# A change to a kernel

A Trainium2 kernel in raw Bass. Each change is traced through the code before it is run; then its result is given, and at the end why.

## The inputs

From the reference program:

~~~python
D_MODEL = 1024
BATCH = 1
SEQ = 256
DEPTH = 2
MLA_HEADS = 8
MLA_NOPE = 64
MLA_ROPE = 32
MLA_V = 64
Q_LORA = 384
KV_LORA = 256
ROPE_BASE = 10000.0
DSA_HEADS = 8
DSA_DIM = 64
IDX_HEADS = 8
IDX_DIM = 32
TOPK_MAX = 256
D_MIX = MLA_HEADS * MLA_V + DSA_HEADS * DSA_DIM
N_EXPERTS = 16
N_GROUPS = 4
EXPERTS_PER_GROUP = N_EXPERTS // N_GROUPS
TOP_K_EXPERTS = 2
GROUP_SCORE_K = 2
D_FF_EXPERT = 512
ALPHA = (2.0 * DEPTH) ** 0.25
BETA = (8.0 * DEPTH) ** -0.25
Q_BLOCK = 128
LN_EPS = 1e-5
RMS_EPS = 1e-6
SPLIT_SIZES = (Q_LORA, KV_LORA, MLA_ROPE, DSA_HEADS * DSA_DIM, DSA_DIM, DSA_DIM,
               IDX_HEADS * IDX_DIM, IDX_DIM, IDX_HEADS)
SPLIT_POINTS = tuple(int(v) for v in np.cumsum(SPLIT_SIZES)[:-1])
IN_COLS = int(sum(SPLIT_SIZES))
DSA_V_START = int(sum(SPLIT_SIZES[:5]))
N_A_LAYERS = DEPTH // 2
N_B_LAYERS = DEPTH - N_A_LAYERS
HG_HEADS = 8
HG_DIM = D_MODEL // HG_HEADS
HG_CHUNK = 32
SW_Q_HEADS = 16
SW_KV_HEADS = 4
SW_WINDOW = 128
REL_BUCKETS = 32
def setup_inputs(seed=0):
    out = dict(first_inputs(seed))
    for name, value in second_inputs(seed + 1).items():
        if name != "x":
            out[name + "_2"] = value
    return out
def setup_inputs(seed=0):
    import zlib
    import numpy as np
    out = dict(_drawn_inputs(seed))
    spreads = {}
    factors = {'q_norm_g': 8.0,
     'kv_norm_g': 8.0,
     'router_bias': 3.987,
     'hgrn_lb_logits_2': 4.801,
     'hgrn_gnorm_w_2': 30.892,
     'swa_sinks_2': 24.175,
     'rel_bias_2': 4.093,
     'ffn_conv_b_2': 8.0}
    for name, (base, spread) in spreads.items():
        noise = np.random.default_rng([zlib.crc32(name.encode()), seed]).standard_normal(out[name].shape)
        drawn = base * np.exp(spread * noise) if base else spread * noise
        out[name] = __import__('jax').numpy.asarray(drawn.astype(out[name].dtype))
    for name, factor in factors.items():
        out[name] = (out[name] * factor).astype(out[name].dtype)
    return out
~~~

## The kernel

This version passes the check below. Parts that the changes do not touch are left out, as marked.

~~~python
from contextlib import ExitStack
import numpy as np
import concourse.bass as bass
from concourse import mybir
from concourse.alu_op_type import AluOpType as ALU
F32 = mybir.dt.float32
F32R = mybir.dt.float32r
I32 = mybir.dt.int32
U32 = mybir.dt.uint32
ACT = mybir.ActivationFunctionType
AX = mybir.AxisListType
P = 128
T = 256
NT = T // P
D = 1024
KD = D // P
DEPTH = 2
# ... lines 18 to 21 left out
Q_LORA, KV_LORA, ROPE, HEADS, HD, IDX_HEADS, IDX_DIM = 384, 256, 32, 8, 64, 8, 32
# ... lines 23 to 39 left out
NK = sum(KEYS)
SLOPES = [2.0 ** (-8.0 * (h + 1) / HEADS) for h in range(HEADS)]
E, GROUPS, EPG, FF = 16, 4, 4, 512
CAP = 64
PAIRS = E // 2
MF = FF // P
HG_HEADS, HG_DIM = 8, 128
LEVELS = [1, 2, 4, 8, 16, 32, 64]
SWQ, SWKV, SWD = 16, 4, 64
# ... lines 49 to 53 left out
NSLOT = 12
EXTRA = 6
SLOT = 2048
RAW_SLOTS = 6
DOWN = GC // 2
# ... lines 59 to 64 left out
        self.place, self.before, self.step, self.turns = place, before, 0, 1
# ... lines 66 to 87 left out
def const_arrays():
    t = np.arange(T, dtype=np.float32)
    half = ROPE // 2
# ... lines 91 to 94 left out
    before = np.triu(np.ones((P, P), np.float32), 1)
# ... lines 96 to 131 left out
def plan():
    ring, banks = Ring(NSLOT + EXTRA), Ring(8)
    ring.size = RAW_SLOTS
# ... lines 135 to 139 left out
    def job(*name, bank=None):
        J[name] = banks.take(bank)
    plan_norm(job, 0, "in", False)
    job(0, "gains")
    for l in range(DEPTH):
# ... lines 145 to 150 left out
                  "q00", "q01", "q10", "q11", "krT", "kn0", "kn1", "kn2", "kn3", "v0", "v1", "qT0", "qT1", "qT2", "qT3"]:
            job(l, n)
        plan_heads(job, l, 2 * HEADS)
# ... lines 154 to 161 stand in the diff
                    load((l, f"{m}{e}{i}p{p}"), ("quarter_used", 2 * (PAIRS * l + p) + q + 1, 0) if q < 2 else (l, ("Hg", "Hu")[q - 2] + str(p)), places.pop(0))
            for i in range(2):
                for e in range(2):
# ... lines 165 to 171 stand in the diff
                job(l, f"Hu{p}", bank=3)
            if p:
                for n, b in (("M00", 7), ("M01", 5), ("M10", 6), ("M11", 3)):
                    job(l, f"{n}{p - 1}", bank=b)
            if p < PAIRS:
                job(l, f"A{p}", bank=4)
                for n in range(4 if p % 2 and p < PAIRS - 1 else 0):
                    job(l, f"G{p // 2 + 1}{n}", bank=n % 2)
                job(l, f"ST{p}", bank=7)
                job(l, f"Y0{p}", bank=5)
                job(l, f"Y1{p}", bank=6)
# ... lines 183 to 263 left out
def build(nc, io, out):
    W, J, freed, order = plan()
    with ExitStack() as ctx:
        def sb(name, shape, dt=F32):
            return ctx.enter_context(nc.sbuf_tensor(name, shape, dt))
        sems = {}
        def sem(name):
            if name not in sems:
                sems[name] = ctx.enter_context(nc.semaphore(name))
            return sems[name]
        bank_full = [sem(f"bank_full{b}") for b in range(8)]
        bank_free = [sem(f"bank_free{b}") for b in range(8)]
        slot_full = [sem(f"slot_full{s}") for s in range(NSLOT + EXTRA)]
        bank = [ctx.enter_context(nc.psum_tensor(f"bank{b}", [P, 512], F32)) for b in range(8)]
        slots = [sb(f"slot{s}", [P, SLOT]) for s in range(RAW_SLOTS)]
        with ExitStack() as first_block:
            slots += [first_block.enter_context(nc.sbuf_tensor(f"slot{s}", [P, SLOT], F32)) for s in range(RAW_SLOTS, NSLOT)]
# ... lines 281 to 284 left out
        x_tok = sb("x_tok", [P, NT, D])
        res = sb("res", [P, NT, D])
        with ExitStack() as routed:
            onehot, tok_high = (routed.enter_context(nc.sbuf_tensor(*n, F32R)) for n in (("onehot", [P, NT, E * CAP]), ("tok_high", [P, NT, D])))
# ... lines 289 to 291 left out
        ln_gb = sb("ln_gb", [P, 2, D])
# ... lines 293 to 295 left out
        tables = sb("tables", [P, (len(LEVELS) + 1) * P])
        causal, negdist, before = tables[:, 0:NK], tables[:, NK:2 * NK], tables[:, 2 * NK:2 * NK + P]
# ... lines 298 to 303 stand in the diff
        ln_mv = sb("ln_mv", [P, NT, 2])
        ln_std = sb("ln_std", [P, NT])
# ... lines 306 to 311 left out
        pos = sb("pos", [P, CAP])
# ... lines 313 to 326 left out
        rounds = sb("rounds", [P, DEPTH], I32)
        slot_gates = sb("slot_gates", [P, PAIRS])
# ... lines 329 to 334 left out
        hidden = [("xe", KD, 4 * CAP), ("silu", FF), ("act", FF), ("actT", MF, 2 * CAP)]
        with ExitStack() as expert_stage:
            def stage(name, shape, dt=F32R):
                return expert_stage.enter_context(nc.sbuf_tensor(name, shape, dt))
            stage("under_hidden", [P, sum(int(np.prod(n[1:])) for n in hidden)], F32)
            tok_low = stage("tok_low", [P, NT, D])
# ... lines 341 to 366 left out
        def spread(tokens, t):
            return tokens[:, t, :].rearrange("p (h q c) -> p h c q", h=2, c=4)
        def grouped(tokens, t):
            return tokens[:, t, :].rearrange("p (h c q) -> p h c q", h=2, c=4)
# ... lines 371 to 377 left out
        G = carve([("qT", 8, T), ("kraw", 2, T), ("kR", SWKV, T), ("v", NT, T), ("prob", 6, NK)])
# ... lines 379 to 388 left out
        def loaded(eng, name, i=None):
            u = W[name]
            v = 16 * (u.before + 1)
            eng.wait_ge(slot_full[u.place], v if i is None else v + i * (16 * u.step))
            return u
        def reuse(pe, name, i=None):
            u = J[name]
            if u.before > 0:
                pe.wait_ge(bank_free[u.place], at(u, i))
            return bank[u.place]
        def done(ins, name):
            ins.then_inc(bank_full[J[name].place], 1)
# ... lines 401 to 405 left out
        def evacuated(eng, name, i=None):
            eng.wait_ge(bank_free[J[name].place], at(J[name], i, 1))
        class Chain:
            def __init__(self, eng, name):
                self.eng, self.sem, self.n, self.base = eng, sem(name), 0, None
            def __call__(self, ins):
                self.n += 1
                ins.then_inc(self.sem, 1)
                self.eng.wait_ge(self.sem, self.n if self.base is None else self.base + self.n)
# ... lines 415 to 417 left out
        def more_rounds(eng, l):
            eng.wait_ge(sem("rounds_ready"), l + 1)
            return eng.value_load(rounds[0:1, l:l + 1], min_val=0, max_val=T // CAP - 1)
# ... lines 421 to 487 left out
        def _(sp):
            last, begun = {}, set()
            sp.dma_start(ident[:, :], io["c_ident"]).then_inc(sem("ident_in"), 16)
            for t in range(NT):
                sp.dma_start(x_tok[:, t, :], io["x"][0, P * t:P * (t + 1), :]).then_inc(sem(f"x_in{t}"), 16)
# ... lines 493 to 512 left out
            def overflow(l, body):
                n_rounds = more_rounds(sp, l)
                with sp.If(n_rounds > 0):
                    with sp.Fori(0, n_rounds) as r:
                        with sp.Fori(0, PAIRS) as p:
                            sp.wait_ge(over(l, "added"), r * PAIRS + p + 1)
                            for name in body:
                                for src, k, n in w_src(name, p):
                                    sp.dma_start(slot(W[name], k, n), rows_of(name, src, k)).then_inc(over(l, "loaded"), 16)
                    sp.wait_ge(over(l, "done"), 1)
# ... lines 523 to 535 left out
            for t in range(NT):
                sp.wait_ge(sem("ln_done"), norms - NT + t + 1)
                sp.dma_start(out[0, P * t:P * (t + 1), :], x_tok[:, t, :]).then_inc(sem("stored"), 16)
            sp.wait_ge(sem("stored"), 16 * NT)
        @block.gpsimd
        def _(pool):
            pool.memset(ones[:, :], 1.0).then_inc(sem("pool_set"), 1)
            pool.memset(eps[:, 0:1], LN_EPS).then_inc(sem("pool_set"), 1)
            pool.memset(eps[:, 1:2], RMS_EPS).then_inc(sem("pool_set"), 1)
# ... lines 545 to 549 left out
            def norm_rows(k, g, b):
                if k:
                    pool.wait_ge(sem("ln_done"), 2 * k)
                pool.dma_start(ln_gb[:, 0, :], g.unsqueeze(0).to_broadcast([P, D])).then_inc(sem("ln_rows"), 16)
                pool.dma_start(ln_gb[:, 1, :], b.unsqueeze(0).to_broadcast([P, D])).then_inc(sem("ln_rows"), 16)
# ... lines 555 to 588 left out
            pool.wait_ge(sem("ln_done"), 8)
# ... lines 590 to 622 left out
        def _(act):
# ... lines 624 to 632 left out
            def copy(dst, src):
                return nc.scalar.activation(dst, src, ACT.Copy)
# ... lines 635 to 640 left out
            def split_slot(l, name, n):
                raw = slot(loaded(act, (l, name)), KD, 256)
# ... lines 643 to 651 left out
            def std_of(k, t):
                act.wait_ge(sem("ln_moments"), 2 * k + t + 1)
                nc.scalar.activation(ln_std[:, t:t + 1], ln_mv[:, t, 1:2], ACT.Sqrt, bias=eps[:, 0:1]).then_inc(sem("ln_root"), 1)
# ... lines 655 to 672 stand in the diff
                if j >= 4:
                    act.wait_ge(sem("out_used"), 4 * l + j - 3)
# ... lines 675 to 692 left out
            def mixer(l):
# ... lines 694 to 727 left out
                nc.scalar.activation(A["rstd"][:, 0, :], b[:, 0:T], ACT.Sqrt, bias=eps[:, 1:2], scale=1.0 / Q_LORA)
                drained(nc.scalar.activation(A["rstd"][:, 1, :], b[:, T:2 * T], ACT.Sqrt, bias=eps[:, 1:2], scale=1.0 / KV_LORA), (l, "ms"))
                for i, n in enumerate("de"):
# ... lines 731 to 749 left out
                for j in range(4, 8):
                    split_out(l, j)
# ... lines 752 to 757 stand in the diff
                def pair(p):
                    b = produced(act, (l, f"Hg{p}"))
                    drained(nc.scalar.activation(B["silu"], b[:, :], ACT.Silu), (l, f"Hg{p}"))
                    b = produced(act, (l, f"A{p}"))
                    drained(copy(B["actT"], b[:, :].rearrange("p (c n) -> p c n", c=MF)), (l, f"A{p}"))
                    if p % 2 and p < PAIRS - 1:
                        for n in range(4):
                            tokens(p // 2 + 1, n)
                    b = produced(act, (l, f"ST{p}"))
                    for e in range(2):
                        rows = slice(CAP * e, CAP * (e + 1))
                        copy(slot_gates[rows, p:p + 1], b[rows, T + 2 * p + e:T + 2 * p + e + 1])
                    drained(copy(onehotT[:, p % 2, :], b[:, 0:T]), (l, f"ST{p}"))
                    evacuated(act, (l, f"ST{p}"))
                    for g in range(2):
                        b = produced(act, (l, f"Y{g}{p}"))
                        nc.scalar.activation(y_high[:, 512 * g:512 * (g + 1)], b[:, :], ACT.Copy, scale=slot_gates[:, p:p + 1]).then_inc(sem("y_high"), 1)
                for n in range(4):
                    tokens(0, n)
                for p in range(PAIRS):
                    pair(p)
            def overflow(l):
                n_rounds = more_rounds(act, l)
                with act.If(n_rounds > 0):
                    with act.Fori(0, n_rounds) as r:
                        with act.Fori(0, PAIRS) as p:
                            n = r * PAIRS + p
                            act.wait_ge(over(l, "pe"), 5 * n + 1)
                            for g in range(2):
                                copy(B["xe"][:, 4 * g:4 * g + 4, 0:P], bank[g][:, :].rearrange("p (c n) -> p c n", c=4))
                            copy(B["sgp"], bank[6][:, 0:T]).then_inc(over(l, "act"), 1)
                            act.wait_ge(over(l, "pe"), 5 * n + 2)
                            nc.scalar.activation(B["silu"], bank[2][:, :], ACT.Silu).then_inc(over(l, "act"), 1)
                            act.wait_ge(over(l, "pe"), 5 * n + 3)
                            copy(B["actT"], bank[4][:, :].rearrange("p (c n) -> p c n", c=MF)).then_inc(over(l, "act"), 1)
                            act.wait_ge(over(l, "pe"), 5 * n + 4)
                            for g in range(2):
                                last = copy(B["y"][:, 512 * g:512 * (g + 1)], bank[5 + g][:, :])
                            last.then_inc(over(l, "act"), 1)
# ... lines 797 to 808 left out
            def recurrent():
                names = [f"h{n}{i}" for n in "qf" for i in range(4)]
                def split_rows(n):
                    u = loaded(act, (2, rows_name(n)))
                    for ab in range(2):
                        half = slice(SLOT // 2 * ab, SLOT // 2 * (ab + 1))
                        copy(flat(w_high[n % 2])[:, half], slots[u.place][:, half]).then_inc(sem("high_ready"), 1)
# ... lines 816 to 826 left out
                for i in range(4):
# ... lines 828 to 832 left out
                    drained(nc.scalar.activation(C["Pd"][:, 2 * i:2 * i + 2, :], b[:, :].rearrange("p (c n) -> p c n", c=2), ACT.Sigmoid), (2, f"hf{i}"))
# ... lines 834 to 852 left out
                for t in range(NT):
                    act.wait_ge(sem("head_sums"), t + 1)
                    sums = hsum[:, HG_HEADS * t:HG_HEADS * (t + 1)]
                    nc.scalar.activation(sums, sums, ACT.Sqrt, bias=eps[:, 1:2], scale=1.0 / HG_DIM).then_inc(sem("head_roots"), 1)
# ... lines 857 to 863 left out
            def split_down(l, i):
# ... lines 865 to 867 left out
                for k in range(2):
                    half = slice(SLOT // 2 * k, SLOT // 2 * (k + 1))
                    copy(flat(w_high[i % 2])[:, half], slots[u.place][:, half]).then_inc(sem("high_ready"), 1)
# ... lines 871 to 917 left out
            drained(copy(G["v"], b[:, :].rearrange("p (c n) -> p c n", c=2)), (3, "vv"))
            b = produced(act, (3, "kv0"))
            split_slot(3, names[2], KV_UNIT + 2)
            drained(copy(G["kraw"], b[:, :].rearrange("p (c n) -> p c n", c=2)), (3, "kv0"))
            for i in range(4):
# ... lines 923 to 925 left out
                drained(copy(G["qT"][:, 2 * i:2 * i + 2, :], b[:, :].rearrange("p (c n) -> p c n", c=2)), (3, f"sq{i}"))
                if i == 0:
                    for j in range(SWKV):
                        b = produced(act, (3, f"kR{j}"))
                        drained(copy(G["kR"][:, j, :], b[:, 0:T]), (3, f"kR{j}"))
# ... lines 931 to 938 left out
        def _(dve):
# ... lines 940 to 956 left out
                    dve.wait_ge(sem("ln_rows"), 32 * (k + 1))
# ... lines 958 to 986 left out
            def low_out(l, j):
                dve.wait_ge(sem("high_ready"), 2 * OUT_UNIT[l] + j + 1)
                V.tensor_tensor(ring_half(w_low, j), out_half(l, j), ring_half(w_high, j).bitcast(F32), ALU.subtract).then_inc(sem("split"), 1)
            def low_mix(l, j):
                b = produced(dve, (l, f"O{j}"))
                dve.wait_ge(sem("mix_high"), HEADS * l + j + 1)
                drained(V.tensor_tensor(x_low[:, j, :], b[:, 0:T], x_high[:, j, :].bitcast(F32), ALU.subtract), (l, f"O{j}"))
            def mixer(l):
# ... lines 995 to 1020 left out
                half = ROPE // 2
# ... lines 1022 to 1028 left out
                V.tensor_tensor(dst[:, :, NOPE + half:QK], dst[:, :, NOPE + half:QK], tmp[:, :, half:ROPE], ALU.add).then_inc(sem("kr_roped"), 1)
# ... lines 1030 to 1035 left out
                for t in range(NT):
                    q = A["q_tok"][:, t, :].rearrange("p (h n) -> p h n", h=HEADS)
                    x1, x2 = q[:, :, NOPE:NOPE + half], q[:, :, NOPE + half:QK]
                    rt = A["rt"][:, :, :].rearrange("p a b -> p (a b)").rearrange("p (j h n) -> p j h n", j=4, h=HEADS)
                    c = rope_cs[:, t:t + 1, 0:half].to_broadcast([P, HEADS, half])
                    s = rope_cs[:, t:t + 1, half:ROPE].to_broadcast([P, HEADS, half])
# ... lines 1042 to 1045 left out
                    V.tensor_tensor(x1, rt[:, 0], rt[:, 1], ALU.subtract)
# ... lines 1047 to 1058 left out
                for p in range(HEADS + 4):
# ... lines 1060 to 1066 left out
                    if 1 <= p <= HEADS:
                        reciprocals(l, p - 1)
                    if 2 <= p < HEADS + 2:
# ... lines 1070 to 1075 stand in the diff
                    dve.wait_ge(sem("pool_set2"), 1)
                evacuated(dve, (l, "logit"))
                link(V.tensor_tensor(biased[:, :, :], aff[:, :, :], rbias[:, :].unsqueeze(1).to_broadcast([P, NT, E]), ALU.add))
                v = biased[:, :, :].rearrange("p t (g k) -> p (t g) k", g=GROUPS)
# ... lines 1080 to 1092 left out
                for t in range(NT):
                    last = V.tensor_scalar(chosen[:, t, :], gidx[:, :], bestf[:, t, 0:1], 1.0, ALU.is_equal, ALU.subtract)
# ... lines 1095 to 1103 left out
                dve.wait_ge(sem("chosen_ready"), l + 1)
                link(V.tensor_tensor(gates[:, :, :], aff[:, :, :], chosen[:, :, :], ALU.mult))
                link(V.tensor_reduce(wsum[:, :], gates[:, :, :], AX.X, ALU.add))
# ... lines 1107 to 1112 stand in the diff
                for first, n in ((0, 4), (4, E - 4)):
                    for t in range(NT):
                        last = V.tensor_tensor(onehot[:, t, CAP * first:CAP * (first + n)].rearrange("p (e s) -> p e s", e=n),
# ... lines 1116 to 1131 stand in the diff
                        for h in range(2):
                            b = produced(dve, (l, f"M{t}{h}{p}"))
                            r = res[:, t, 512 * h:512 * (h + 1)]
                            drained(V.tensor_tensor(r, r, b[:, :], ALU.add), (l, f"M{t}{h}{p}"))
                for p in range(PAIRS):
                    b = produced(dve, (l, f"Hu{p}"))
                    evacuated(dve, (l, f"Hg{p}"))
                    columns = "p (h q k) -> p h k q"
                    drained(V.tensor_tensor(B["act"].rearrange("p (h k q) -> p h k q", h=2, k=2), B["silu"].rearrange(columns, h=2, k=2),
                                            b[:, :].rearrange(columns, h=2, k=2), ALU.mult), (l, f"Hu{p}"))
                    if p:
                        add(p - 1)
                    for g in range(2):
                        c = slice(512 * g, 512 * (g + 1))
# ... lines 1146 to 1157 stand in the diff
                        V.tensor_scalar(rank[:, :, :], rank[:, :, :], float(CAP), None, ALU.subtract).then_inc(over(l, "ranked"), 1)
                        with dve.Fori(0, PAIRS) as p:
                            n = r * PAIRS + p
                            dve.wait_ge(over(l, "ranked"), r + 1)
                            two = bass.ds(2 * p, 2)
                            for t in range(NT):
                                last = V.tensor_tensor(B["S"][:, t, 0:P].rearrange("p (e s) -> p e s", e=2),
                                                       rank[:, t, two].unsqueeze(2).to_broadcast([P, 2, CAP]),
                                                       pos[:, :].unsqueeze(1).to_broadcast([P, 2, CAP]), ALU.is_equal)
                            last.then_inc(over(l, "slots"), 1)
                            dve.wait_ge(over(l, "slots"), 2 * n + 1)
                            for t in range(NT):
                                last = V.tensor_tensor(B["SG"][:, t, 0:P].rearrange("p (e s) -> p e s", e=2),
                                                       B["S"][:, t, 0:P].rearrange("p (e s) -> p e s", e=2),
                                                       gates[:, t, two].unsqueeze(2).to_broadcast([P, 2, CAP]), ALU.mult)
                            last.then_inc(over(l, "slots"), 1)
                            dve.wait_ge(over(l, "act"), 4 * n + 2)
                            columns = "p (h q k) -> p h k q"
                            V.tensor_tensor(B["act"].rearrange("p (h k q) -> p h k q", h=2, k=2), B["silu"].rearrange(columns, h=2, k=2),
                                            bank[3][:, :].rearrange(columns, h=2, k=2), ALU.mult).then_inc(over(l, "hidden"), 1)
                            dve.wait_ge(over(l, "pe"), 5 * n + 5)
                            for t in range(NT):
                                for h in range(2):
                                    y = res[:, t, 512 * h:512 * (h + 1)]
                                    last = V.tensor_tensor(y, y, bank[out_banks[2 * t + h]][:, :], ALU.add)
                            last.then_inc(over(l, "added"), 1)
                            dve.wait_ge(over(l, "added"), n + 2)
                    V.tensor_copy(most[:, 3:4], most[:, 0:1]).then_inc(over(l, "done"), 1)
# ... lines 1186 to 1195 stand in the diff
                    dve.wait_ge(sem("x_high_ready"), 4 * times_before + n + 1)
                    x = (slice(None), slice(4 * g, 4 * g + 4), slice(P * t, P * (t + 1)))
                    b = produced(dve, (l, f"{y}xT{t}{g}"))
                    drained(V.tensor_tensor(x_low[x], b[:, :].rearrange("p (c n) -> p c n", c=4), x_high[x].bitcast(F32), ALU.subtract), (l, f"{y}xT{t}{g}"))
            def low_slot(l, name, n):
                raw = slot(W[(l, name)], KD, 256)
                for ab in range(2):
                    dve.wait_ge(sem("high_ready"), 2 * n + ab + 1)
                    V.tensor_tensor(w_low[n % 2][:, ab, :, :], raw[:, :, P * ab:P * (ab + 1)], w_high[n % 2][:, ab, :, :].bitcast(F32), ALU.subtract)\
                        .then_inc(sem("split"), 1)
            def recurrent():
# ... lines 1207 to 1214 left out
                V.tensor_tensor(lb[:, 0:2, :], lb[:, 0:2, :], lb[:, 2:3, :].to_broadcast([P, 2, 8]), ALU.subtract).then_inc(sem("lb_shifted"), 1)
# ... lines 1216 to 1222 left out
                def low_rows(n):
                    u = W[(2, rows_name(n))]
                    for ab in range(2):
                        half = slice(SLOT // 2 * ab, SLOT // 2 * (ab + 1))
                        dve.wait_ge(sem("high_ready"), 2 * (HG_UNIT + 8 + n) + ab + 1)
                        V.tensor_tensor(flat(w_low[n % 2])[:, half], slots[u.place][:, half], flat(w_high[n % 2])[:, half].bitcast(F32), ALU.subtract)\
# ... lines 1229 to 1286 left out
            def low_down(l, i):
                raw = slots[W[(l, f"Fw{i}")].place]
                for k in range(2):
                    half = slice(SLOT // 2 * k, SLOT // 2 * (k + 1))
                    dve.wait_ge(sem("high_ready"), 2 * (FFN_UNIT[l] + 2 * STEPS + i) + k + 1)
                    V.tensor_tensor(flat(w_low[i % 2])[:, half], raw[:, half], flat(w_high[i % 2])[:, half].bitcast(F32), ALU.subtract).then_inc(sem("split"), 1)
                dve.wait_ge(sem("g_high"), (l - 2) * DOWN + i + 1)
                V.tensor_tensor(g_low[i % 2][:, :, :], F["gT"][:, 2 * i:2 * i + 2, :], g_high[i % 2][:, :, :].bitcast(F32), ALU.subtract).then_inc(sem("g_low"), 1)
# ... lines 1295 to 1372 left out
        def _(pe):
            mm = nc.tensor.matmul
# ... lines 1375 to 1378 left out
            def tok(t):
                return slice(P * t, P * (t + 1))
# ... lines 1381 to 1388 left out
            def heads(l, n, score, value, probs, probsT):
                for p in range(n // 2 + 3):
                    if p < n // 2:
                        bs = [reuse(pe, (l, f"S{2 * p + i}")) for i in range(2)]
# ... lines 1393 to 1423 left out
            def split_out(l):
                bs = [[reuse(pe, (l, f"y{t}{h}")) for h in range(2)] for t in range(NT)]
# ... lines 1426 to 1552 left out
            def route(l):
# ... lines 1554 to 1557 left out
                for t in range(NT):
                    for g in range(2):
                        pe.wait_ge(sem(("ln_half", "ln_done")[g]), 4 * l + t + 1)
                        b = reuse(pe, (l, f"yxT{t}{g}"))
                        for c in range(4):
                            last = nc.tensor.transpose(b[:, tok(c)], x_tok[:, t, tok(4 * g + c)], ident[:, :])
                        done(last, (l, f"yxT{t}{g}"))
                    for c in range(KD):
                        if c % 4 == 0:
                            evacuated(pe, (l, f"yxT{t}{c // 4}"))
                        last = mm(scores[:, E * t:E * (t + 1)], xT[:, c, tok(t)], router[:, c, :], start=(c == 0), stop=(c == KD - 1))
# ... lines 1569 to 1571 left out
                mm(b[:, 0:E], before, chosen[:, 0, :], start=True, stop=True)
                mm(b[:, E:2 * E], before, chosen[:, 1, :], start=True, stop=False)
                mm(b[:, E:2 * E], ones[:, :], chosen[:, 0, :], start=False, stop=True)
                done(product(b[:, 2 * E:3 * E], lambda c: ones[:, :], lambda c: chosen[:, c, :], NT), (l, "rank"))
            def gate_up(l, banks_gu, xe, names):
                for q, (m, half) in enumerate((m, half) for half in range(2) for m in "gu"):
                    ws = [slot(W[(l, f"{m}{e}{half}{names}")], 4, 512) for e in range(2)]
                    for c in range(4):
                        for e in range(2):
                            rows = slice(CAP * e, CAP * (e + 1))
                            last = mm(banks_gu["gu".index(m)][rows, :], xe[:, 4 * half + c, rows], ws[e][:, c, :],
# ... lines 1583 to 1590 stand in the diff
                                  start=(c == 0), stop=(c == MF - 1))
                    yield h, last
            def experts(l):
                def tokens(j, n):
                    b = reuse(pe, (l, f"G{j}{n}"))
                    for i in range(2):
                        parts = [(x, t) for t in range(NT) for x in (tok_high, tok_low)]
                        for k, (x, t) in enumerate(parts):
# ... lines 1599 to 1604 stand in the diff
                        for h in range(2):
                            b = reuse(pe, (l, f"M{t}{h}{p}"))
                            evacuated(pe, (l, f"Y{h}{p}"))
                            c = slice(512 * h, 512 * (h + 1))
                            mm(b[:, :], onehotT[:, p % 2, tok(t)], y_high[:, c], start=True, stop=False)
                            done(mm(b[:, :], onehotT[:, p % 2, tok(t)], y_low[:, c], start=False, stop=True), (l, f"M{t}{h}{p}"))
# ... lines 1611 to 1617 stand in the diff
                        loaded(pe, (l, f"g{e}0{names}"))
                    for q, last in gate_up(l, bs, B["xe"][:, :, P * (p % 2):P * (p % 2 + 1)], names):
                        if q < 2:
# ... lines 1621 to 1626 stand in the diff
                                loaded(pe, (l, f"{m}{e}{half}{names}"))
                    if p:
                        scatter(p - 1)
                    b = reuse(pe, (l, f"A{p}"))
                    evacuated(pe, (l, f"Hu{p}"))
                    for c in range(MF):
                        last = nc.tensor.transpose(b[:, tok(c)], B["act"][:, tok(c)], ident[:, :])
                    done(last, (l, f"A{p}"))
                    if p == 0:
                        pe.wait_ge(sem("slots_ready"), 2 * l + 2)
                        pe.wait_ge(sem("gates_ready"), l + 1)
                    if p % 2 and p < PAIRS - 1:
                        for n in range(4):
                            tokens(p // 2 + 1, n)
                    b = reuse(pe, (l, f"ST{p}"))
                    hot = [onehot[:, t, tok(p)].bitcast(F32) for t in range(NT)]
                    for t in range(NT):
                        nc.tensor.transpose(b[:, tok(t)], hot[t], ident[:, :])
                    for t in range(NT):
                        last = mm(b[:, T:T + E], hot[t], gates[:, t, :], start=(t == 0), stop=(t == NT - 1))
# ... lines 1647 to 1665 stand in the diff
            def overflow(l):
                n_rounds = more_rounds(pe, l)
                with pe.If(n_rounds > 0):
                    with pe.Fori(0, n_rounds) as r:
                        with pe.Fori(0, PAIRS) as p:
                            n = r * PAIRS + p
                            pe.wait_ge(over(l, "added"), n + 1)
                            pe.wait_ge(over(l, "slots"), 2 * n + 2)
                            for g in range(2):
                                for c in range(4):
                                    product(bank[g][:, tok(c)], lambda t: spread(x_tok, t)[:, g, c, :], lambda t: B["S"][:, t, 0:P], NT)
                            for t in range(NT):
                                last = nc.tensor.transpose(bank[6][:, tok(t)], B["SG"][:, t, 0:P], ident[:, :])
                            last.then_inc(over(l, "pe"), 1)
                            pe.wait_ge(over(l, "act"), 4 * n + 1)
                            pe.wait_ge(over(l, "loaded"), 16 * 12 * (n + 1))
                            for q, last in gate_up(l, [bank[2], bank[3]], B["xe"][:, :, 0:P], f"p{PAIRS - 1}"):
                                if q == 3:
                                    last.then_inc(over(l, "pe"), 1)
                            pe.wait_ge(over(l, "hidden"), n + 1)
                            for c in range(MF):
                                last = nc.tensor.transpose(bank[4][:, tok(c)], B["act"][:, tok(c)], ident[:, :])
                            last.then_inc(over(l, "pe"), 1)
                            pe.wait_ge(over(l, "act"), 4 * n + 3)
                            for c in range(MF):
                                for h, last in down(l, [bank[5], bank[6]], c, f"p{PAIRS - 1}"):
                                    pass
                            last.then_inc(over(l, "pe"), 1)
                            pe.wait_ge(over(l, "act"), 4 * n + 4)
                            for t in range(NT):
                                for h in range(2):
                                    last = mm(bank[out_banks[2 * t + h]][:, :], B["sgp"][:, tok(t)], B["y"][:, 512 * h:512 * (h + 1)], start=True, stop=True)
                            last.then_inc(over(l, "pe"), 1)
            for l in range(DEPTH):
# ... lines 1700 to 1703 left out
                transpose_x(l, "m", lambda t, g: pe.wait_ge(sem(("ln_half", "ln_done")[g]), 4 * l + 2 + t + 1))
# ... lines 1705 to 1789 left out
            def next_x(l, y, k):
                transpose_x(l, y, lambda t, g: pe.wait_ge(sem(("ln_half", "ln_done")[g]), 2 * k + t + 1))
# ... lines 1792 to 1794 left out
            def feed_forward(l):
# ... lines 1796 to 1812 left out
                bs = [[reuse(pe, (l, f"z{t}{h}")) for h in range(2)] for t in range(NT)]
                def unit(i, tiles, halves=range(2)):
# ... lines 1815 to 1817 left out
                    for k in range(2):
                        first, final = i == 0 and k == 0, i == DOWN - 1 and k == 1
# ... lines 1820 to 1843 left out
            transpose_x(2, "z", lambda t, g: pe.wait_ge(sem(("ln_half", "ln_done")[g]), 2 * 5 + t + 1))
# ... lines 1845 to 1887 left out
~~~

## The check

Each version is built for the chip and then run in the instruction-level simulator with its race detector on. The run must end, and the outputs must be finite and agree with the reference within bounds. A version can fail by a data race, a semaphore race, a deadlock, NaN or inf, wrong values, a read of memory that it has not written, or a refusal by the build. The simulator fills memory that was never written with NaN and refuses most reads of bytes that still belong to an earlier tile.

## Change 1, to the kernel above

~~~diff
--- before.py
+++ after.py
@@ -154,8 +154,9 @@
         for b, n in enumerate(("y00", "y01", "y10", "y11", "yxT00", "yxT01", "yxT10", "yxT11", "logit", "rank")):
             job(l, n, bank=b % 8)
         quarters = [(m, i) for i in range(2) for m in "gu"]
-        blocks = [(None, NSLOT, RAW_SLOTS)[n % 3] for n in range(12 * PAIRS // RAW_SLOTS - 1)] + [NSLOT]
-        places = [b if b is None else b + i for b in blocks for i in range(RAW_SLOTS)]
+        scratch, late = list(range(NSLOT, NSLOT + EXTRA)), list(range(RAW_SLOTS, NSLOT))
+        rounds = 12 * PAIRS // (NSLOT + EXTRA)
+        places = (4 * [None] + scratch + 2 * [None] + late) * rounds + scratch
         for p in range(PAIRS):
             for q, (m, i) in enumerate(quarters):
                 for e in range(2):
@@ -165,7 +166,7 @@
                     load((l, f"w{e}{i}p{p}"), (l, f"Y1{p}") if i else ("rows_used", PAIRS * l + p + 1, 0), places.pop(0))
         order.append(("overflow", l, [n for n in order[-12:]]))
         for n in range(4):
-            job(l, f"G0{n}", bank=n % 2)
+            job(l, f"G0{n}", bank=(0, 1, 5, 6)[n])
         for p in range(PAIRS + 1):
             if p < PAIRS:
                 job(l, f"Hg{p}", bank=2)
@@ -298,6 +299,7 @@
         levels = tables[:, :].bitcast(I32).rearrange("p (l t) -> p l t", t=P)
         rep = sb("rep", [P, 2, P])
         eps = sb("eps", [P, 2])
+        loaded_table = sb("loaded_table", [P, 1])
         gains = sb("gains", [P, 10])
         gain_rows = sb("gain_rows", [10, P])
         ln_stats = sb("ln_stats", [P, NT, 2, 6])
@@ -655,18 +657,21 @@
             def norm_std(k):
                 for t in range(NT):
                     std_of(k, t)
+            def high_rows(t):
+                copy(grouped(tok_high, t), spread(x_tok, t)).then_inc(sem("tok_high"), 1)
             def norm_and_transposed(l):
                 def half(t, g):
                     b = produced(act, (l, f"yxT{t}{g}"))
                     drained(copy(xT[:, 4 * g:4 * g + 4, P * t:P * (t + 1)], b[:, :].rearrange("p (c n) -> p c n", c=4)), (l, f"yxT{t}{g}"))
                 std_of(2 * l, 0)
                 half(0, 0)
+                half(0, 1)
                 std_of(2 * l, 1)
-                half(0, 1)
+                nc.scalar.activation(loaded_table[:, :], eps[:, 0:1], ACT.Sigmoid)
                 half(1, 0)
                 half(1, 1)
-                for t in range(NT):
-                    copy(grouped(tok_high, t), spread(x_tok, t)).then_inc(sem("tok_high"), 1)
+                act.wait_ge(sem("ln_done"), 4 * l + 2)
+                high_rows(0)
             def split_out(l, j):
                 if j % 2 == 0:
                     loaded(act, (l, f"wo{j // 2}"))
@@ -752,6 +757,7 @@
             def experts(l):
                 b = produced(act, (l, "logit"))
                 drained(nc.scalar.activation(aff[:, :, :], b[:, 0:NT * E].rearrange("p (t e) -> p t e", t=NT), ACT.Sigmoid), (l, "logit"))
+                high_rows(1)
                 def tokens(j, n):
                     b = produced(act, (l, f"G{j}{n}"))
                     drained(copy(B["xe"][:, 2 * n:2 * n + 2, :], b[:, :].rearrange("p (c n) -> p c n", c=2)), (l, f"G{j}{n}"))
@@ -1070,6 +1076,9 @@
                         copy_probs(l, p - 2, A["probT"])
                 for j in range(4, 8):
                     low_out(l, j)
+            def low_rows_of_tokens(l, t):
+                dve.wait_ge(sem("tok_high"), NT * l + t + 1)
+                V.tensor_tensor(grouped(tok_low, t), spread(x_tok, t), grouped(tok_high, t).bitcast(F32), ALU.subtract).then_inc(sem("tok_low"), 1)
             def route(l):
                 if l == 0:
                     dve.wait_ge(sem("router_in"), 80)
@@ -1107,6 +1116,7 @@
                 link(V.reciprocal(wsum[:, :], wsum[:, :]))
                 V.tensor_tensor(gates[:, :, :], gates[:, :, :], wsum[:, :].unsqueeze(2).to_broadcast([P, NT, E]), ALU.mult).then_inc(sem("gates_ready"), 1)
                 dve.wait_ge(sem("gates_ready"), l + 1)
+                low_rows_of_tokens(l, 0)
                 b = produced(dve, (l, "rank"))
                 link(V.scalar_tensor_tensor(rank[:, :, :], b[:, 0:NT * E].rearrange("p (t e) -> p t e", t=NT), 1.0, chosen[:, :, :], ALU.add, ALU.mult))
                 drained(V.tensor_reduce(most[:, 0:1], b[:, NT * E:NT * E + E], AX.X, ALU.max), (l, "rank"))
@@ -1116,16 +1126,14 @@
                                                rank[:, t, first:first + n].unsqueeze(2).to_broadcast([P, n, CAP]),
                                                pos[:, :].unsqueeze(1).to_broadcast([P, n, CAP]), ALU.is_equal)
                     last.then_inc(sem("slots_ready"), 1)
+                    if first == 0:
+                        low_rows_of_tokens(l, 1)
                 evacuated(dve, (l, "rank"))
                 link(V.tensor_scalar(most[:, 1:2], most[:, 0:1], float(CAP), None, ALU.is_gt))
                 for r in range(2, T // CAP):
                     link(V.scalar_tensor_tensor(most[:, 1:2], most[:, 0:1], float(r * CAP), most[:, 1:2], ALU.is_gt, ALU.add))
                 V.tensor_copy(rounds[:, l:l + 1], most[:, 1:2]).then_inc(sem("rounds_ready"), 1)
                 link(V.tensor_scalar(res[:, :, :], x_tok[:, :, :], ALPHA, None, ALU.mult))
-            def low_rows_of_tokens(l):
-                for t in range(NT):
-                    dve.wait_ge(sem("tok_high"), NT * l + t + 1)
-                    V.tensor_tensor(grouped(tok_low, t), spread(x_tok, t), grouped(tok_high, t).bitcast(F32), ALU.subtract).then_inc(sem("tok_low"), 1)
             def experts(l):
                 def add(p):
                     for t in range(NT):
@@ -1146,12 +1154,13 @@
                         b = produced(dve, (l, f"Y{g}{p}"))
                         dve.wait_ge(sem("y_high"), 2 * (PAIRS * l + p) + g + 1)
                         drained(V.scalar_tensor_tensor(y_low[:, c], b[:, :], slot_gates[:, p:p + 1], y_high[:, c].bitcast(F32), ALU.mult, ALU.subtract), (l, f"Y{g}{p}"))
+                n_rounds = more_rounds(dve, l)
                 add(PAIRS - 1)
                 for t in range(NT):
                     for h in range(2):
                         evacuated(dve, (l, f"M{t}{h}{PAIRS - 1}"))
-            def overflow(l):
-                n_rounds = more_rounds(dve, l)
+                return n_rounds
+            def overflow(l, n_rounds):
                 with dve.If(n_rounds > 0):
                     V.tensor_copy(most[:, 2:3], most[:, 0:1]).then_inc(over(l, "added"), 1)
                     with dve.Fori(0, n_rounds) as r:
@@ -1186,10 +1195,8 @@
             for l in range(DEPTH):
                 mixer(l)
                 norm(2 * l, l, "y", True)
-                low_rows_of_tokens(l)
                 route(l)
-                experts(l)
-                overflow(l)
+                overflow(l, experts(l))
                 norm(2 * l + 1, l, "m", False)
             def low_tokens(l, y, times_before):
                 for n, (t, g) in enumerate((t, g) for t in range(NT) for g in range(2)):
@@ -1583,8 +1590,9 @@
                                       start=(half == 0 and c == 0), stop=(half == 1 and c == 3))
                         if c == 3:
                             yield q, last
-            def down(l, outs, c, names):
-                for h, out in enumerate(outs):
+            def down(l, outs, c, names, halves=(0, 1)):
+                for h in halves:
+                    out = outs[h]
                     for e in range(2):
                         rows = slice(CAP * e, CAP * (e + 1))
                         last = mm(out[rows, :], B["actT"][:, c, rows], slot(W[(l, f"w{e}{c // 2}{names}")], 2, 1024)[:, c % 2, 512 * h:512 * (h + 1)],
@@ -1599,6 +1607,24 @@
                             last = mm(b[:, T * i:T * (i + 1)], x[:, t, tok(2 * n + i)], onehot[:, t, 4 * CAP * j:4 * CAP * (j + 1)],
                                       start=(k == 0), stop=(k == len(parts) - 1))
                     done(last, (l, f"G{j}{n}"))
+                def first_tokens():
+                    bs = [reuse(pe, (l, f"G0{n}")) for n in range(4)]
+                    def parts(n, i, some):
+                        for x, t in some:
+                            last = mm(bs[n][:, T * i:T * (i + 1)], x[:, t, tok(2 * n + i)], onehot[:, t, 0:4 * CAP],
+                                      start=(x is tok_high and t == 0), stop=(x is tok_low and t == 1))
+                        return last
+                    pe.wait_ge(sem("tok_high"), NT * (l + 1))
+                    pe.wait_ge(sem("tok_low"), NT * l + 1)
+                    pe.wait_ge(sem("slots_ready"), 2 * l + 1)
+                    begin, end = [(tok_high, 0), (tok_low, 0), (tok_high, 1)], [(tok_low, 1)]
+                    for n in range(4):
+                        parts(n, 0, begin)
+                    pe.wait_ge(sem("tok_low"), NT * (l + 1))
+                    for n in range(4):
+                        parts(n, 0, end)
+                    for n in range(4):
+                        done(parts(n, 1, begin + end), (l, f"G0{n}"))
                 def scatter(p):
                     evacuated(pe, (l, f"ST{p}"))
                     for t in range(NT):
@@ -1611,7 +1637,7 @@
                 def pair(p):
                     names = f"p{p}"
                     if p % 2 == 0:
-                        for n in range(4):
+                        for n in range(2):
                             evacuated(pe, (l, f"G{p // 2}{n}"))
                     bs = [reuse(pe, (l, f"Hg{p}")), reuse(pe, (l, f"Hu{p}"))]
                     for e in range(2):
@@ -1621,6 +1647,9 @@
                             last.then_inc(sem("quarter_used"), 1)
                         else:
                             done(last, (l, ("Hg", "Hu")[q - 2] + str(p)))
+                        if q == 1 and p % 2 == 0:
+                            for n in range(2, 4):
+                                evacuated(pe, (l, f"G{p // 2}{n}"))
                         if q < 3:
                             m, half = "ugu"[q], (0, 1, 1)[q]
                             for e in range(2):
@@ -1647,19 +1676,20 @@
                     done(last, (l, f"ST{p}"))
                     evacuated(pe, (l, f"A{p}"))
                     bs = [reuse(pe, (l, f"Y{h}{p}")) for h in range(2)]
-                    for c in range(MF):
-                        if c % 2 == 0:
-                            for e in range(2):
-                                loaded(pe, (l, f"w{e}{c // 2}{names}"))
+                    for e in range(2):
+                        loaded(pe, (l, f"w{e}0{names}"))
+                    for c in range(2):
                         for h, last in down(l, bs, c, names):
-                            if c == MF - 1:
-                                done(last, (l, f"Y{h}{p}"))
-                        if c == 1:
-                            last.then_inc(sem("rows_used"), 1)
-                pe.wait_ge(sem("tok_low"), NT * (l + 1))
-                pe.wait_ge(sem("slots_ready"), 2 * l + 1)
-                for n in range(4):
-                    tokens(0, n)
+                            pass
+                    last.then_inc(sem("rows_used"), 1)
+                    for e in range(2):
+                        loaded(pe, (l, f"w{e}1{names}"))
+                    for half in range(2):
+                        for c in range(2, MF):
+                            for h, last in down(l, bs, c, names, [half]):
+                                pass
+                        done(last, (l, f"Y{half}{p}"))
+                first_tokens()
                 for p in range(PAIRS):
                     pair(p)
                 scatter(PAIRS - 1)
~~~

### Trace

1. The hunks in order:
- Expert loads get a new place list: 4 ring slots, scratch 12..17, 2 ring slots, late 6..11.
- `G0{n}` moves to banks 0, 1, 5, 6.
- New `loaded_table` [P, 1].
- ACT: `high_rows(t)`, `half(0, 1)` ahead of `std_of(2 * l, 1)`, an extra Sigmoid, and `high_rows(1)` after the logit drain.
- DVE: `low_rows_of_tokens(l, t)` is split and placed inside `route`; `more_rounds` moves ahead of `add(PAIRS - 1)`.
- PE: `down` takes halves, new `first_tokens`, later waits for G chunks 2 and 3, and Y0 finished before Y1.

2. Place list. There are 12 * 8 = 96 loads per layer. `rounds` = 96 // 18 = 5, and 5 * 18 + 6 = 96, so `pop(0)` neither runs dry nor leaves a remainder. Ring loads number 30, as with the five `None` blocks before. The first trip puts loads 0..3 in the ring, 4..9 in 12..17, 10..11 in the ring and 12..17 in 6..11. The second trip repeats this at distance 18. The last six loads, 90..95, reuse the slots of loads 76..81, at distance 14.

3. Can a load wait on a pair that needs that same load? Load 90 is pair 7, index 6. Its slot held load 76, pair 6, index 4, a quarter with q = 2, freed by Hg6. Load 95 takes the slot of load 81, index 9 of pair 6, a `w` row with i = 0, freed by `rows_used` of pair 6. Pair 6 needs only loads up to 83, so no cycle forms. At distance 18, load 18 (pair 1) waits on load 0 (pair 0), also earlier.

4. Does the overflow body still hold twelve distinct slots? `order[-12:]` covers loads 84..95, in places 6..11 and 12..17. That is the same set as before, so its names and slots agree between SP and PE.

5. Scratch is now first written at load 4 instead of load 6. The guard on what lies under slots 12..17 is in left-out SP lines. The printed lines show that scratch still precedes late and that every expert load follows the layer's earlier loads. Nothing printed contradicts the earlier position.

6. Banks. By `b % 8`, `logit` is on 0, `rank` on 1, `yxT01` on 5 and `yxT10` on 6. G00..G03 follow them on 0, 1, 5, 6. `reuse` waits for the earlier occupant: ACT drains logit, yxT01 and yxT10, and DVE drains rank. Y00 (bank 5) and Y10 (bank 6) then wait for G02 and G03. Plan order per bank is yxT, G, Y, M, matching PE order. G1n goes back to `n % 2`. Bank 5's increments come from ACT and then DVE, but PE fills Y00 only after G02 is freed, so they are ordered.

7. Accumulation in `first_tokens`. For n = 0, columns 0:256 get high0 (start), low0, high1, and after the wait low1 (stop). The same happens in the three other banks. Only then does i = 1 start on columns 256:512. The Trainium skill (PSUM page) says a starting matmul clears the written bits of the whole 2 KiB bank on its quadrants. Is an unfinished group hit? The i = 0 group in each bank is complete before the i = 1 start, and interleaving is only across different banks. The data of i = 0 remains. This closes.

8. Semaphores for l = 0. ACT gives `tok_high` 1, then 2 after logit. DVE waits 1 before rank work and 2 after the first onehot piece. PE waits `tok_high` 2, `tok_low` 1, `slots_ready` 1, then `tok_low` 2. DVE produces tok_low 1, rank drain, slots_ready 1, tok_low 2. PE has issued rank before `first_tokens`, and ACT's second row copy needs only logit. For l = 1 the thresholds are 4, 3, 3, 4. No circular wait exists.

9. Who may overwrite under these reads? DVE has waited for `tok_high` 2l+2 before the next norm rewrites x_tok, so ACT's late read is ordered. `tok_high` of l = 1 is written after ACT met all G results of l = 0, and PE finished reading before signalling G33. DVE's own read led to `tok_low`, which PE waited for. The first `high_rows(0)` waits `ln_done` 4l+2, both token tiles of norm 2l.

10. `half(0, 1)` before `std_of(2 * l, 1)`. PE's yxT01 waits `ln_done` 4l+1. Would DVE need root 2 first? The earlier order already required `ln_half` of tile 0 before root 2. The DVE norm body is left out, so whether the second half of tile 0 also comes before that root is not shown. A per-tile finish fits the count `4 * l + t + 1`. This leaves a hang as residual risk, not a finding.

11. The extra Sigmoid reads `eps[:, 0:1]`, already read by `std_of` on ACT, and writes `loaded_table`, which nobody reads. All writers are ACT, and the write of layer 1 comes after ACT's wait for `logit` of layer 0, which PE signals only after it has waited for ACT's later drains of `yxT10` and `yxT11`. It is a legal SBUF-to-SBUF operand, with growth of 4 bytes or one padded unit.

12. Chunk waits. `gate_up` half 0 reads `xe` chunks 0..3, written by n = 0, 1. After q = 1 is yielded and before q = 2 begins, PE waits n = 2, 3, which write chunks 4..7. Odd pairs use the same `xe`, already awaited. At p = 2, G10..G13 are checked against banks 0, 1, 0, 1, with no later occupant filled before those waits. ACT overwrites `xe` only after G results that PE issues behind the odd pair's quarters.

13. `down`. c = 0, 1 run both halves, then `rows_used` rises. `w{e}0` serves exactly c // 2 = 0. Then half 0 does c = 2, 3 and `done` Y0; half 1 does c = 2, 3 and `done` Y1. `w{e}1` is freed by Y1, after its last reader. Start falls at c = 0 and stop at c = 3 per bank. Is `y_high` overwritten while `scatter(p - 1)` reads it, now that Y0 signals sooner? Scatter stands earlier on PE, and matmuls complete in program order, so no. While PE writes bank 6, ACT and DVE read bank 5, so there is no collision; DVE reads only after `y_high`.

14. `more_rounds(dve, l)` waits `rounds_ready` l+1, incremented by DVE in `route`. The returned value is passed to `overflow`, and `experts(l)` is evaluated first. `low_rows_of_tokens` sits between chained steps without touching the chain's count, and its operands are disjoint from rank and gates.

15. Weighing. Plan counts, banks, groups and semaphores all close. The riskiest new access is the interleaved first gather into banks 5 and 6, closed by `reuse` in `first_tokens` and by finishing i = 0 in every bank before i = 1. What remains is the unseen norm order, which would hang, and the unseen scratch guard. A pass is the forecast.

Verdict before the run: it passes the check (chance of passing: 80 in 100).

### Result

The version passed the check. It also gave the right result on a Trainium2 chip.

## Why change 1 passed

A near version failed with a data race:

~~~text
RaceCondition: Single-core race (core 0)
READ(ln_gb) without proper synchronization with prior op WRITE(tok_high) which is Activation instruction #107, but this READ is only synchronized with Activation instructions through #106.
Prior Instruction I-1269 : ACT Activation wait:S[ln_done]>=1 out=[dt.float32r@tok_high_set:[[2048, 128], [1, 1024]]] in=[dt.float32@x_tok_set:[[2048, 128], [512, 2], [1, 4], [4, 128]], 0, 1, 0] func=ActivationFunctionType.Copy  update:S[tok_high]++1
[cut]
~~~

From that version to this one (the hunks that bear on the fault; 7 others are left out):

~~~diff
--- before.py
+++ after.py
@@ -658,20 +658,19 @@
                 for t in range(NT):
                     std_of(k, t)
+            def high_rows(t):
+                copy(grouped(tok_high, t), spread(x_tok, t)).then_inc(sem("tok_high"), 1)
             def norm_and_transposed(l):
                 def half(t, g):
                     b = produced(act, (l, f"yxT{t}{g}"))
                     drained(copy(xT[:, 4 * g:4 * g + 4, P * t:P * (t + 1)], b[:, :].rearrange("p (c n) -> p c n", c=4)), (l, f"yxT{t}{g}"))
-                def high_rows(t):
-                    act.wait_ge(sem("ln_done"), 4 * l + t + 1)
-                    copy(grouped(tok_high, t), spread(x_tok, t)).then_inc(sem("tok_high"), 1)
                 std_of(2 * l, 0)
-                high_rows(0)
+                half(0, 0)
+                half(0, 1)
                 std_of(2 * l, 1)
                 nc.scalar.activation(loaded_table[:, :], eps[:, 0:1], ACT.Sigmoid)
-                half(0, 0)
-                half(0, 1)
                 half(1, 0)
                 half(1, 1)
-                high_rows(1)
+                act.wait_ge(sem("ln_done"), 4 * l + 2)
+                high_rows(0)
             def split_out(l, j):
                 if j % 2 == 0:
~~~

The place most easily broken is the ACT write of `tok_high`. `tok_high` is opened inside `with ExitStack() as routed:`, and `ln_gb = sb("ln_gb", [P, 2, D])` stands outside that block. The two can therefore share bytes; the message confirms it by setting a READ of `ln_gb` against a WRITE of `tok_high`. No address is printed.

The near version called `high_rows(0)` right after `std_of(2 * l, 0)`, behind `act.wait_ge(sem("ln_done"), 4 * l + t + 1)`. For l = 0, t = 0 that is the printed `ln_done>=1`, so only token tile 0 of the norm was finished. The unordered reader is likely DVE's norm of tile 1, still reading gain or bias rows; the message does not name that instruction.

This version runs `high_rows(0)` after all four halves and after `act.wait_ge(sem("ln_done"), 4 * l + 2)`, and `high_rows(1)` later still, after the logit drain. Both tiles of the norm are then done with `ln_gb`. Before change 1 both copies stood behind `half(1, 1)`, whose transpose PE issues only after `ln_done` reaches 4l + 2.

The deciding rule, that a write into reused bytes must follow the old owner's last read, comes from the code's scopes and the message. How Pool's later row loads into `ln_gb` are kept off a live `tok_high` rests on left-out call sites.

The trace in hindsight. The forecast was right, but its main reason was not the deciding one. Step 9 quoted the decisive wait, `ln_done` 4l+2, "both token tiles of norm 2l", yet tied it to `x_tok` and never noted that `tok_high` lies over `ln_gb`. Step 15 named banks 5 and 6 as the riskiest access instead.

Recounted: 96 loads, five trips of 18 plus 6, 30 ring loads, and thresholds 4, 3, 3, 4 for l = 1.

Step 5 rested on left-out SP lines and step 10 on the left-out norm body. The pass shows no hang from the `half(0, 1)` order and no reported fault from the earlier scratch load; the lines themselves remain unseen.

To carry over. When a copy into a buffer allocated in a closed `ExitStack` is moved earlier, find the tensor allocated after that scope and check that the copy's wait covers its last reader, here both tiles of the norm and not only the tile being copied.
